# A change to a kernel

A Trainium2 kernel in Tile for eight cores. Each change is traced through the code before it is run; then its result is given, and at the end why.

## The inputs

From the reference program:

~~~python
D_MODEL = 2048
BATCH = 1
SEQ = 256
DEPTH = 1
CHUNK = 64
N_LEFT_CHUNKS = 8
BAND = (N_LEFT_CHUNKS + 1) * CHUNK
ATT_WIDTH = D_MODEL // 2
ATT_HEADS = 8
ATT_HEAD_DIM = ATT_WIDTH // ATT_HEADS
MAX_REL = 128
REL_SIZE = 2 * MAX_REL + 1
GRN_WIDTH = D_MODEL - ATT_WIDTH
GRN_HEADS = 8
GRN_KEY_DIM = GRN_WIDTH // GRN_HEADS
GRN_VAL_DIM = GRN_WIDTH // GRN_HEADS
MIX_WIDTH = ATT_WIDTH + GRN_WIDTH
IN_COLS = 3 * ATT_WIDTH + 4 * GRN_WIDTH
D_FF = -(-8 * D_MODEL // (3 * 256)) * 256
EPS = 1e-6
kernel_name = "hybrid_chunk_attn_hgrn2_block"
_drawn_inputs = setup_float32
def setup_float32(seed: int = 0) -> dict:
    key = jax.random.key(0)
    ks = jax.random.split(key, 16)
    f32 = jnp.float32
    x = jax.random.normal(ks[0], (BATCH, SEQ, D_MODEL), f32)
    norm1_gain = 1.0 + 0.02 * jax.random.normal(ks[1], (DEPTH, D_MODEL), f32)
    w_in = jax.random.normal(ks[2], (DEPTH, D_MODEL, IN_COLS), f32) * D_MODEL ** -0.5
    rel_bias = 0.1 * jax.random.normal(ks[3], (DEPTH, ATT_HEADS, REL_SIZE), f32)
    lower_bounds = 0.1 * jax.random.normal(ks[4], (DEPTH + 1, GRN_WIDTH), f32)
    grn_norm_gain = 1.0 + 0.02 * jax.random.normal(ks[5], (DEPTH, GRN_VAL_DIM), f32)
    attn_out_gain = 1.0 + 0.02 * jax.random.normal(ks[6], (DEPTH, ATT_WIDTH), f32)
    w_out = jax.random.normal(ks[7], (DEPTH, MIX_WIDTH, D_MODEL), f32) * MIX_WIDTH ** -0.5
    norm2_gain = 1.0 + 0.02 * jax.random.normal(ks[8], (DEPTH, D_MODEL), f32)
    w_gate = jax.random.normal(ks[9], (DEPTH, D_MODEL, D_FF), f32) * D_MODEL ** -0.5
    w_up = jax.random.normal(ks[10], (DEPTH, D_MODEL, D_FF), f32) * D_MODEL ** -0.5
    w_down = jax.random.normal(ks[11], (DEPTH, D_FF, D_MODEL), f32) * D_FF ** -0.5
    final_gain = 1.0 + 0.02 * jax.random.normal(ks[12], (D_MODEL,), f32)
    return {"x": x, "norm1_gain": norm1_gain, "w_in": w_in, "rel_bias": rel_bias,
            "lower_bounds": lower_bounds, "grn_norm_gain": grn_norm_gain,
            "attn_out_gain": attn_out_gain, "w_out": w_out, "norm2_gain": norm2_gain,
            "w_gate": w_gate, "w_up": w_up, "w_down": w_down, "final_gain": final_gain}
def setup_float32(seed=0):
    import zlib
    import numpy as np
    out = dict(_drawn_inputs(seed))
    spreads = {}
    factors = {'lower_bounds': 8.0,
     'grn_norm_gain': 6.814,
     'attn_out_gain': 4.566,
     'norm2_gain': 4.718,
     'final_gain': 2.903}
    for name, (base, spread) in spreads.items():
        noise = np.random.default_rng([zlib.crc32(name.encode()), seed]).standard_normal(out[name].shape)
        drawn = base * np.exp(spread * noise) if base else spread * noise
        out[name] = __import__('jax').numpy.asarray(drawn.astype(out[name].dtype))
    for name, factor in factors.items():
        out[name] = (out[name] * factor).astype(out[name].dtype)
    return out
def setup_inputs():
    return {k: jnp.asarray(v).astype(jnp.bfloat16) for k, v in setup_float32(0).items()}
~~~

## The kernel

This version passes the check below.

~~~python
import concourse.bass as bass
from concourse import mybir
BF = mybir.dt.bfloat16
F32 = mybir.dt.float32
U8 = mybir.dt.uint8
ACT = mybir.ActivationFunctionType
ALU = mybir.AluOpType
AXX = mybir.AxisListType.X
EPS = 1e-6
G8 = [list(range(8))]
A8 = ("core_a", "core_b", "hbm")
SCALE = 128 ** -0.5
SYNC = mybir.DependencyInfo(mybir.DependencyClass.Sync, mybir.DependencyReason.DATA)
def input_shard_spec():
    return {
        "rel_bias": (None, A8, None),
        "lower_bounds": (None, A8),
        "attn_out_gain": (None, A8),
        "w_out": (None, None, A8),
        "norm2_gain": (None, A8),
        "w_gate": (None, None, A8),
        "w_up": (None, None, A8),
        "w_down": (None, None, A8),
        "final_gain": (A8,),
    }
def kernel(tc, ins, outs):
    nc = tc.nc
    with tc.sbuf_pool(name="sb", bufs=1) as sb:
        with tc.manual_schedule():
            _body(tc, nc, ins, outs, sb)
def _body(tc, nc, ins, outs, sb):
    with tc.psum_pool(name="ps", bufs=1) as pp:
        _stages(tc, nc, ins, outs, sb, pp)
def _stages(tc, nc, ins, outs, sb, pp):
    turn = [0, 8]
    def bank(dt=F32, j=None):
        if j is None:
            j = 7 - turn[0] % turn[1]
            turn[0] += 1
        return pp.tile([128, 512 if dt == F32 else 1024], dt, name=f"bank{j}", tag=f"bank{j}")
    def T(name, shape, dt=BF, tag=None):
        return sb.tile(shape, dt, name=name, **({"tag": tag} if tag else {}))
    V, A, P, PE, SP = nc.vector, nc.scalar, nc.gpsimd, nc.tensor, nc.sync
    wm = T("wm", [128, 512])
    V.memset(wm[:].bitcast(F32), 0.0)
    def warm(n, wj=None):
        wb = bank(j=wj)
        for _ in range(n):
            PE.matmul(wb[:], lhsT=wm[:, 0:128], rhs=wm[:], start=True, stop=True)
    warm(5)
    inflight = []
    def load(out, in_, depth=4, after=(), eng=SP):
        i_ = eng.dma_start(out=out, in_=in_).ins
        deps = [d for d in after]
        if depth and len(inflight) >= depth:
            deps.append(inflight[-depth])
        for d in deps:
            tc.add_manual_dep(i_, d.name, SYNC, reason="load pacing")
        inflight.append(i_)
        return i_
    x = ins["x"][0]
    xs = T("xs", [128, 2, 2048])
    xsf = xs[:].rearrange("p h c -> p (h c)")
    xv = x.rearrange("(h p) c -> p h c", p=128)
    for c in range(4):
        load(xs[:, :, c * 512:(c + 1) * 512], xv[:, :, c * 512:(c + 1) * 512], depth=0)
    pid = SP.partition_id()
    par = pid % 2
    pr = pid // 2
    wv = ins["w_in"][0].rearrange("(k p) c -> p k c", p=128)
    winb = T("winb", [128, 3, 16, 256])
    win = [winb[:, r] for r in range(3)]
    wg_own = T("wgown", [128, 16, 128])
    tbase = [4096 - par * 1024, par * 1024, 5120 - par * 3072]
    qoff = [((pr + 3 - r) % 4) * 256 for r in range(3)]
    col = [SP.snap(tbase[r] + qoff[r]) for r in range(3)]
    gcol = SP.snap(pid * 128 + 6144)
    owncol = SP.snap(pid * 256)
    def load_win(r, k0, k1, **kw):
        load(win[r][:, k0:k1, :], wv[:, k0:k1, bass.ds(col[r], 256)], **kw)
    A.preload_act_table_set("natural_log_exp_and_others")
    g1r = T("g1r", [16, 128])
    A.dma_start(out=g1r[:], in_=ins["norm1_gain"][0].rearrange("(k p) -> k p", p=128))
    apid = A.partition_id()
    acol = A.snap((4096 - (apid % 2) * 1024) + ((apid // 2 + 3) % 4) * 256)
    for c in range(4):
        load(win[0][:, 4 * c:4 * c + 4, :], wv[:, 4 * c:4 * c + 4, bass.ds(acol, 256)], depth=0, eng=A)
    identf = T("identf", [128, 128], F32)
    P.memset(identf[:], 0.0)
    P.affine_select(out=identf[:], in_=identf[:], compare_op=ALU.not_equal, fill=1.0, base=0,
                    pattern=[[-1, 128]], channel_multiplier=1)
    ident = T("ident", [128, 128])
    V.tensor_copy(ident[:], identf[:])
    rext = nc.dram_tensor("rext", [512], BF)
    rb = ins["rel_bias"][0]
    P.dma_start(out=rext[0:257].rearrange("(o c) -> o c", o=1), in_=rb[0:1, 0:257])
    P.dma_start(out=rext[257:512].rearrange("(c o) -> c o", o=1), in_=rb[0:1, 256:257].broadcast_to([255, 1]))
    lbr = T("lbr", [128, 2])
    P.dma_start(out=lbr[:], in_=ins["lower_bounds"].rearrange("r p -> p r"))
    gn = T("gn", [128, 1])
    P.dma_start(out=gn[:], in_=ins["grn_norm_gain"].rearrange("o p -> p o"))
    ag = T("ag", [128, 1])
    P.dma_start(out=ag[:], in_=ins["attn_out_gain"].rearrange("o p -> p o"))
    g2 = T("g2", [128, 2])
    P.dma_start(out=g2[:], in_=ins["norm2_gain"][0].rearrange("(b p) -> p b", p=128))
    fg = T("fg", [128, 256])
    P.dma_start(out=fg[:], in_=ins["final_gain"][:].rearrange("(o c) -> o c", o=1).broadcast_to([128, 256]))
    anti = T("anti", [128, 128])
    P.memset(anti[:], 0.0)
    P.affine_select(out=anti[:], in_=anti[:], compare_op=ALU.not_equal, fill=1.0, base=-127,
                    pattern=[[1, 128]], channel_multiplier=1)
    cmf = T("cmf", [128, 128], F32)
    P.memset(cmf[:], 1.0)
    P.affine_select(out=cmf[:], in_=cmf[:], compare_op=ALU.is_ge, fill=0.0, base=0,
                    pattern=[[1, 128]], channel_multiplier=-1)
    ones = T("ones", [128, 128])
    V.memset(ones[:], 1.0)
    ones8 = T("ones8", [8, 128], F32)
    V.memset(ones8[:], 1.0)
    epsb = T("epsb", [128, 1], F32)
    V.memset(epsb[:], EPS)
    g1p = bank(BF)
    PE.transpose(g1p[:, 0:16], g1r[:], ident[0:16, 0:16])
    g1 = T("g1", [128, 16], F32)
    V.tensor_copy(g1[:], g1p[:, 0:16])
    sndb = T("sndb", [128, 3, 8, 256])
    rcvb = T("rcvb", [128, 3072], F32)
    snd = [sndb[:, 0], sndb[:, 1], sndb[:, 1]]
    rcv2 = [rcvb[:, 1024 * r:1024 * r + 1024].bitcast(BF).rearrange("p (s t) -> p s t", s=8) for r in range(2)]
    rcv = [rcv2[0], rcv2[1], rcv2[1]]
    for r in (0, 2):
        P.memset(snd[r].rearrange("p s t -> p (s t)").bitcast(F32), 0.0)
    hk = T("hk", [128, 2, 128])
    for b in range(2):
        src = rext[1 + 128 * b:1 + 128 * b + 128]
        P.dma_start(out=hk[:, b, :], in_=bass.AP(tensor=src.tensor, offset=src.offset, ap=[[1, 128], [1, 128]]))
    def rsqrt_mean(out, in_, n, tmp):
        p = out.shape[0]
        A.activation(tmp, in_, ACT.Ln, bias=epsb[0:p, :], scale=1.0 / n)
        A.activation(out, tmp, ACT.Exp, scale=-0.5)
    vpid = V.partition_id()
    vpr = vpid // 2
    vq = [V.snap(((vpr + 3 - r) % 4) * 2) for r in range(3)]
    vp0 = V.snap(((vpr + 1) % 4) * 2)
    xt = T("xt", [128, 16, 256])
    xo = T("xo", [128, 2, 2, 128], F32)
    junk = xo[:, 0].rearrange("p b t -> p (b t)").bitcast(BF)
    mx = [T(f"mx{h}", [128, 2, 128]) for h in range(2)]
    mall = [T(f"mall{h}", [128, 8, 2, 128]) for h in range(2)]
    sa = [T(f"sa{h}", [1, 128], F32) for h in range(2)]
    saall = [T(f"saall{h}", [8, 128], F32) for h in range(2)]
    x2g = [T(f"x2g{h}", [128, 2, 128]) for h in range(2)]
    h2b = T("h2b", [128, 2, 8, 2, 128])
    h2 = [h2b[:, h] for h in range(2)]
    sx = [T(f"sx{h}", [1, 128], F32) for h in range(2)]
    sxall = [T(f"sxall{h}", [8, 128], F32) for h in range(2)]
    sndf = sndb[:].rearrange("p r s t -> p (r s t)")
    ff = [sndf[:, 768 * h:768 * h + 768].rearrange("p (n t) -> p n t", n=6) for h in range(2)]
    gsb, slb, usb = [sndf[:, 1536 * i:1536 * i + 1536].bitcast(F32).rearrange("p (n t) -> p n t", n=6)
                     for i in (1, 2, 3)]
    falla = [T(f"falla{h}", [128, 8, 3, 128]) for h in range(2)]
    fallb = [T(f"fallb{h}", [128, 8, 2, 128]) for h in range(2)]
    fall5 = [mall[h][:].rearrange("p r s t -> p (r s t)")[:, 0:1152].rearrange("p (r t) -> p r t", r=9) for h in range(2)]
    fin = [T(f"fin{h}", [128, 128], F32) for h in range(2)]
    finall = [rcvb[:, 1024 * h:1024 * h + 1024].rearrange("p (r c) -> p r c", r=8) for h in range(2)]
    ssf = [T(f"ssf{h}", [128, 1], F32) for h in range(2)]
    ssall = [T(f"ssall{h}", [128, 8, 1], F32) for h in range(2)]
    wo = T("wo", [128, 16, 256])
    wov = ins["w_out"][0].rearrange("(k p) c -> p k c", p=128)
    wgu = T("wgu", [128, 16, 2, 704])
    gv = ins["w_gate"][0].rearrange("(k p) c -> p k c", p=128)
    uv = ins["w_up"][0].rearrange("(k p) c -> p k c", p=128)
    wl = xsf[:, 0:2048].rearrange("p (k c) -> p k c", k=16)
    wd = winb[:].rearrange("p r k c -> p (r k c)").rearrange("p (r b c) -> p r b c", r=8, b=6)
    dv = ins["w_down"][0].rearrange("(r q) c -> r q c", q=704)
    def load_gu(c0, c1, **kw):
        for c in range(c0, c1):
            load(wgu[:, 2 * c:2 * c + 2, 0, :], gv[:, 2 * c:2 * c + 2, :], **kw)
            load(wgu[:, 2 * c:2 * c + 2, 1, :], uv[:, 2 * c:2 * c + 2, :])
    shared = [t[:] for t in [rcvb] + mall + saall + [h2b] + sxall + ssall + falla + fallb]
    with tc.collective(replica_groups=G8, shared_outs=shared, sems=23) as cc:
        sems = list(cc.sems)
        def send(dst, src, pattern="R p f -> S p R f", a2a=False):
            s = sems.pop(0)
            kw = {"rearrange": pattern} if a2a else {"repeat": pattern}
            inc = cc.remote_dma_broadcast_einops(dst, src, remote_sem=s, **kw)
            return (s, inc, dst)
        def recv(tok):
            cc.wait_inc(tok[0], tok[1], acquire=[tok[2]])
        ss1 = T("ss1", [128, 2, 4], F32)
        pj = [None] * 3
        def proj(r, k0, k1):
            if k0 == 0:
                pj[r] = bank()
            for k in range(k0, k1):
                for b in range(2):
                    PE.matmul(pj[r][:, b * 256:(b + 1) * 256], lhsT=win[r][:, k, b * 128:(b + 1) * 128],
                              rhs=xt[:, k, :], start=(k == 0 and b == 0), stop=(k == 15), skip_group_check=True)
        for c in range(4):
            pt = bank(BF)
            ptv = pt[:].rearrange("p (k h t) -> p k h t", k=4, h=2)
            for k in range(4):
                for h in range(2):
                    cc_ = (4 * c + k) * 128
                    PE.transpose(ptv[:, k, h, :], xs[:, h, cc_:cc_ + 128], ident[:])
            V.tensor_tensor(xt[:, 4 * c:4 * c + 2, :], pt[:, 0:512].rearrange("p (k t) -> p k t", k=2),
                            g1[:, 4 * c:4 * c + 2].unsqueeze(2).broadcast_to([128, 2, 256]), op=ALU.mult)
            for k in (2, 3):
                A.activation(xt[:, 4 * c + k, :], pt[:, 256 * k:256 * k + 256], ACT.Copy,
                             scale=g1[:, 4 * c + k:4 * c + k + 1])
        for c in range(4):
            for h in range(2):
                A.activation(junk, xs[:, h, c * 512:(c + 1) * 512], ACT.Square, accum_out=ss1[:, h, c:c + 1])
        proj(0, 0, 16)
        def evac(r, rb_=None):
            src = pj[r][:].rearrange("p (b t) -> p b t", b=2)
            dst = snd[r][:, bass.ds(vq[r], 2), :]
            if rb_ is None:
                return V.tensor_copy(dst, src)
            return V.tensor_tensor(dst, src, rb_[:].unsqueeze(1).broadcast_to([128, 2, 256]), op=ALU.mult)
        for c in range(4):
            load_win(1, 4 * c, 4 * c + 4)
        for c in range(2):
            load_win(2, 4 * c, 4 * c + 4)
        e0 = evac(0)
        a0 = send(rcv[0], snd[0], "R p S f -> S p R f", a2a=True)
        for c in range(2, 4):
            load_win(2, 4 * c, 4 * c + 4, after=[e0.ins] if c == 2 else [])
        mq = T("mq", [1, 128])
        V.memset(mq[:], 0.0)
        V.memset(mq[:, 0:64], 1.0)
        mk = T("mk", [1, 128])
        V.memset(mk[:], 0.0)
        V.memset(mk[:, 64:128], -1e30)
        cm = T("cm", [128, 256], U8)
        for h in range(2):
            V.tensor_copy(cm[:, 128 * h:128 * h + 128], cmf[:])
            V.memset(cm[0:64, 128 * h + 64:128 * h + 128], 0)
        cmask = T("cmask", [128, 256], F32)
        V.memset(cmask[:], 1.0)
        for c in range(4):
            V.memset(cmask[:, 64 * c:64 * c + 1], 0.0)
        at = T("at", [128, 2, 128])
        V.memset(at[:], 0.0)
        load_wg = lambda c, **kw: load(wg_own[:, 4 * c:4 * c + 4, :], wv[:, 4 * c:4 * c + 4, bass.ds(gcol, 128)], **kw)
        proj(1, 0, 16)
        for c in range(4):
            load_wg(c)
        xown_s = T("xown_s", [128, 2, 256])
        load(xown_s[:], xv[:, :, bass.ds(owncol, 256)])
        load_wo = lambda c, **kw: load(wo[:, 4 * c:4 * c + 4, :], wov[:, 4 * c:4 * c + 4, :], **kw)
        for c in (2, 3, 0):
            load_wo(c)
        s1 = T("s1", [128, 2], F32)
        V.tensor_reduce(s1[:], ss1[:], axis=AXX, op=ALU.add)
        rs1 = T("rs1", [128, 2], F32)
        s1t = T("s1t", [128, 2], F32)
        rsqrt_mean(rs1[:], s1[:], 2048, s1t[:])
        lbe = T("lbe", [128, 4], F32)
        V.tensor_tensor(lbe[:, 0:1], lbr[:, 1:2], lbr[:, 0:1], op=ALU.subtract)
        A.activation(lbe[:, 0:1], lbe[:, 0:1], ACT.Exp)
        V.tensor_scalar(lbe[:, 0:1], lbe[:, 0:1], 1.0, None, op0=ALU.add)
        V.reciprocal(lbe[:, 1:2], lbe[:, 0:1])
        V.tensor_scalar(lbe[:, 2:3], lbe[:, 1:2], -1.0, 1.0, op0=ALU.mult, op1=ALU.add)
        gnf = T("gnf", [128, 1], F32)
        V.tensor_copy(gnf[:], gn[:])
        agf = T("agf", [128, 1], F32)
        V.tensor_copy(agf[:], ag[:])
        g2f = T("g2f", [128, 2], F32)
        V.tensor_copy(g2f[:], g2[:])
        rbp = bank()
        for h in range(2):
            PE.matmul(rbp[:, h * 128:(h + 1) * 128], lhsT=rs1[:, h:h + 1].broadcast_to([128, 128]),
                      rhs=identf[:], start=True, stop=True)
        rbc = T("rbc", [128, 256], F32)
        A.copy(rbc[:], rbp[:, 0:256])
        rbs = T("rbs", [128, 256], F32)
        A.activation(rbs[:], rbp[:, 0:256], ACT.Copy, scale=SCALE ** 0.5)
        proj(2, 0, 16)
        f32t = lambda i: xsf[:, 512 * i:512 * i + 512].bitcast(F32)
        fs, ft, kt, lf, qs, enb, qf = [f32t(i) for i in range(7)]
        fq, qr = [sndf[:, 4096 + 1024 * i:5120 + 1024 * i].bitcast(F32).rearrange("p (s t) -> p s t", s=2) for i in range(2)]
        recv(a0)
        def raw(i):
            V.tensor_tensor(qr[:, i, :], rcv[0][:, bass.ds(vp0 + i, 1), :].rearrange("p o t -> p (o t)"), rbc[:], op=ALU.mult)
            V.tensor_scalar(fq[:, i, :], qr[:, i, :], -40.0, None, op0=ALU.max)
        raw(0)
        evac(1, rbs)
        raw(1)
        A.activation(fs, fq[:, 0, :], ACT.Exp, scale=-1.0)
        A.activation(fs, fs, ACT.Ln, bias=1.0)
        A.activation(fs, fs, ACT.Exp, scale=-1.0)
        V.tensor_scalar(ft, fs, lbe[:, 2:3], lbe[:, 1:2], op0=ALU.mult, op1=ALU.add)
        A.activation(lf, ft, ACT.Ln)
        A.activation(qs, fq[:, 1, :], ACT.Exp, scale=-1.0)
        A.activation(qs, qs, ACT.Ln, bias=1.0)
        A.activation(qs, qs, ACT.Exp, scale=-1.0)
        P.tensor_scalar(kt, ft, -1.0, 1.0, op0=ALU.mult, op1=ALU.add)
        P.tensor_tensor(qf, qr[:, 1, :], qs, op=ALU.mult)
        bt = T("bt", [128, 256], F32)
        V.tensor_tensor_scan(bt[:], cmask[:], lf, 0.0, op0=ALU.mult, op1=ALU.add)
        eb = T("eb", [128, 256], F32)
        A.activation(enb, bt[:], ACT.Exp, scale=-1.0)
        A.activation(eb[:], bt[:], ACT.Exp)
        e2 = evac(2)
        a12 = send(rcv[1], snd[1], "R p S f -> S p R f", a2a=True)
        load_wo(1, after=[e2.ins])
        load_gu(0, 1)
        load(wgu[:, 2:4, 0, :], gv[:, 2:4, :])
        turn[0], turn[1] = 0, 6
        gp = bank()
        for k in range(16):
            PE.matmul(gp[:, 0:256], lhsT=wg_own[:, k, :], rhs=xt[:, k, :], start=(k == 0), stop=(k == 15))
        epid = PE.partition_id()
        pp1 = [PE.snap(((epid // 2 + 2) % 4) * 2 + i) for i in range(2)]
        pp2 = [PE.snap(((epid // 2 + 3) % 4) * 2 + i) for i in range(2)]
        kd = T("kd", [128, 256])
        V.tensor_tensor(kd[:], kt, enb, op=ALU.mult)
        qd = T("qd", [128, 256])
        V.tensor_tensor(qd[:], qf, eb[:], op=ALU.mult)
        kl = T("kl", [128, 256])
        ebl = eb[:].rearrange("p (c t) -> p c t", c=4)[:, :, 63:64]
        V.tensor_tensor(kl[:].rearrange("p (c t) -> p c t", c=4), kd[:].rearrange("p (c t) -> p c t", c=4),
                        ebl.broadcast_to([128, 4, 64]), op=ALU.mult)
        aps = bank()
        for h in range(2):
            PE.matmul(aps[:, h * 128:(h + 1) * 128], lhsT=kd[:, h * 128:(h + 1) * 128], rhs=qd[:, h * 128:(h + 1) * 128],
                      start=True, stop=True)
        klp = bank(BF)
        for h in range(2):
            PE.transpose(klp[:, h * 128:(h + 1) * 128], kl[:, h * 128:(h + 1) * 128], ident[:])
        gr = T("gr", [128, 256], F32)
        gc = T("gc", [128, 256], F32)
        gsg = T("gsg", [128, 256], F32)
        sg = T("sg", [128, 256], F32)
        V.tensor_tensor(gr[:], gp[:, 0:256], rbc[:], op=ALU.mult)
        V.tensor_scalar(gc[:], gr[:], -40.0, None, op0=ALU.max)
        klt = T("klt", [128, 2, 128])
        V.tensor_copy(klt[:].rearrange("p h k -> p (h k)"), klp[:, 0:256])
        for h in range(2):
            V.copy_predicated(at[:, h, :], cm[:, 128 * h:128 * h + 128], aps[:, 128 * h:128 * h + 128])
        A.activation(gsg[:], gc[:], ACT.Exp, scale=-1.0)
        A.activation(gsg[:], gsg[:], ACT.Ln, bias=1.0)
        scs, nms = [], []
        for h in range(2):
            sc = bank()
            for kb in range(h + 1):
                o = sc[:, kb * 128:(kb + 1) * 128]
                PE.matmul(o, lhsT=hk[:, h - kb, :], rhs=anti[:], start=(kb == 0), stop=False, skip_group_check=True)
                if kb == h:
                    PE.matmul(o, lhsT=mq[:], rhs=mk[:], start=False, stop=False, skip_group_check=True)
            scs.append(sc)
        warm(2, wj=1)
        recv(a12)
        vtp = bank(BF)
        vt = T("vt", [128, 2, 2, 128])
        vtv = vtp[:, 0:512].rearrange("p (a b c) -> p a b c", a=2, b=2)
        vi, va = vt[:, 0], vt[:, 1]
        part = lambda q, b: rcv[1][:, bass.ds(q, 1), b * 128:(b + 1) * 128].rearrange("p o t -> p (o t)")
        def values(h):
            for i in range(2):
                PE.transpose(vtv[:, i, h, :], part(pp2[i], h), ident[:])
        def values_c(h):
            A.activation(vt[:, :, h, :], vtv[:, :, h, :], ACT.Copy, scale=rs1[:, h:h + 1])
        def scores(h):
            for kb in range(h + 1):
                PE.matmul(scs[h][:, kb * 128:(kb + 1) * 128], lhsT=part(pp1[0], h), rhs=part(pp1[1], kb),
                          start=False, stop=True, skip_group_check=True)
            nm = T(f"nm{h}", [128, 1], F32)
            V.tensor_reduce(nm[:], scs[h][:, 0:128 * (h + 1)], axis=AXX, op=ALU.max, negate=True)
            nms.append(nm)
        values(0)
        values_c(0)
        A.activation(gsg[:], gsg[:], ACT.Exp, scale=-1.0)
        for h in range(2):
            hs = slice(128 * h, 128 * h + 128)
            P.tensor_tensor(sg[:, hs], gr[:, hs], gsg[:, hs], op=ALU.mult)
        scores(0)
        scores(1)
        values(1)
        pe_, rsum, rinv, pbs, pts = [], [], [], [], []
        for h in range(2):
            nk = 128 * (h + 1)
            pe_.append(T(f"pe{h}", [128, nk], F32))
            rsum.append(T(f"rsum{h}", [128, 1], F32))
            rinv.append(T(f"rinv{h}", [128, 1], F32))
            pbs.append(T(f"pb{h}", [128, nk]))
            pts.append(T(f"pt{h}", [128, nk]))
        def softexp(h):
            A.activation(pe_[h][:], scs[h][:, 0:128 * (h + 1)], ACT.Exp, bias=nms[h][:], accum_out=rsum[h][:])
        def softnorm(h):
            V.reciprocal(rinv[h][:], rsum[h][:])
            V.tensor_scalar(pbs[h][:], pe_[h][:], rinv[h][:], None, op0=ALU.mult)
        def soft_t(h):
            ptp = bank(BF, 0)
            for kb in range(h + 1):
                PE.transpose(ptp[:, kb * 128:(kb + 1) * 128], pbs[h][:, kb * 128:(kb + 1) * 128], ident[:])
            return ptp
        def soft_c(h, ptp):
            A.copy(pts[h][:], ptp[:, 0:128 * (h + 1)])
        softexp(0)
        values_c(1)
        softexp(1)
        up = [bank() for _ in range(2)]
        ub = lambda c: up[c % 2][:, (c // 2) * 128:(c // 2) * 128 + 128]
        def chunk_u(c):
            lo = 64 * (c % 2)
            PE.matmul(ub(c), lhsT=klt[lo:lo + 64, c // 2, :], rhs=vi[lo:lo + 64, c // 2, :],
                      start=True, stop=True)
        chunk_u(0)
        chunk_u(1)
        warm(1, wj=1)
        stb = [T(f"stb{c}", [128, 128]) for c in range(3)]
        stf0 = T("stf0", [128, 128], F32)
        stf1 = T("stf1", [128, 128], F32)
        sts = [None] + stb
        sqa = [T(f"sqa{h}", [128, 128]) for h in range(2)]
        sqo = [T(f"sqo{h}", [128, 128]) for h in range(2)]
        osg = [T(f"osg{h}", [128, 128], F32) for h in range(2)]
        rso = [T(f"rso{h}", [128, 128], F32) for h in range(2)]
        rst = [T(f"rst{h}", [128, 128], F32) for h in range(2)]
        V.tensor_copy(stb[0][:], ub(0))
        softnorm(0)
        V.tensor_copy(stf0[:], ub(0))
        a_sa, a_mx = [], []
        def states():
            chunk_u(2)
            V.scalar_tensor_tensor(stf1[:], in0=stf0[:], scalar=eb[:, 127:128], in1=ub(1), op0=ALU.mult, op1=ALU.add)
            V.scalar_tensor_tensor(stb[2][:], in0=stf1[:], scalar=eb[:, 191:192], in1=ub(2), op0=ALU.mult, op1=ALU.add)
            V.tensor_copy(stb[1][:], stf1[:])
        def mix(h):
            o = bank()
            PE.matmul(o[:, 0:128], lhsT=vi[:, h, :], rhs=at[:, h, :], start=True, stop=False)
            if h == 0:
                PE.matmul(o[:, 64:128], lhsT=sts[1][:], rhs=qd[:, 64:128], start=False, stop=True)
            else:
                PE.matmul(o[:, 0:64], lhsT=sts[2][:], rhs=qd[:, 128:192], start=False, stop=False)
                PE.matmul(o[:, 64:128], lhsT=sts[3][:], rhs=qd[:, 192:256], start=False, stop=True)
            A.activation(sqo[h][:], o[:, 0:128], ACT.Square)
            V.tensor_tensor(osg[h][:], o[:, 0:128], sg[:, h * 128:(h + 1) * 128], op=ALU.mult)
            if h == 0:
                states()
            ptp = soft_t(h)
            soft_c(h, ptp)
            if h == 0:
                warm(1, wj=1)
            sso = bank()
            PE.matmul(sso[:, 0:128], lhsT=ones[:], rhs=sqo[h][:], start=True, stop=True)
            rsqrt_mean(rso[h][:], sso[:, 0:128], 128, rst[h][:])
            oa = bank()
            for kb in range(h + 1):
                PE.matmul(oa[:, 0:128], lhsT=va[:, kb, :], rhs=pts[h][:, kb * 128:(kb + 1) * 128],
                          start=(kb == 0), stop=(kb == h))
            V.tensor_scalar(mx[h][:, 0, :], oa[:, 0:128], agf[:], None, op0=ALU.mult)
            A.activation(sqa[h][:], oa[:, 0:128], ACT.Square)
            V.scalar_tensor_tensor(mx[h][:, 1, :], in0=osg[h][:], scalar=gnf[:], in1=rso[h][:],
                                       op0=ALU.mult, op1=ALU.mult)
            a_mx.append(send(mall[h][:].rearrange("p r a t -> p r (a t)"), mx[h][:].rearrange("p a t -> p (a t)")))
            if h == 0:
                softnorm(1)
            warm(1, wj=1)
            o = bank()
            PE.matmul(o[0:1, 0:128], lhsT=ones[:, 0:1], rhs=sqa[h][:], start=True, stop=True)
            m = V.tensor_copy(sa[h][:], o[0:1, 0:128])
            a_sa.append(send(saall[h][:], sa[h][:], "R p f -> S (R p) f"))
            return m
        m0 = mix(0)
        m1 = mix(1)
        pxo = bank(BF, 0)
        for h in range(2):
            for b in range(2):
                PE.transpose(pxo[:, (2 * h + b) * 128:(2 * h + b + 1) * 128],
                             xown_s[:, h, b * 128:(b + 1) * 128], ident[:])
        warm(2, wj=1)
        A.copy(xo[:].rearrange("p a b t -> p (a b t)"), pxo[:, 0:512])
        gu = [(c, s_) for c in range(8) for s_ in (0, 1)]
        def load_gu2(n, **kw):
            for _ in range(n):
                c, s_ = gu.pop(0)
                load(wgu[:, 2 * c:2 * c + 2, s_, :], (gv, uv)[s_][:, 2 * c:2 * c + 2, :], **kw)
                kw.pop("after", None)
        gu.pop(0), gu.pop(0), gu.pop(0)
        load_gu2(2, after=[m1.ins])
        x2b, a_h2, a_sx, rrs = [], [], [], []
        sqx = [T(f"sqx{h}", [128, 2, 128]) for h in range(2)]
        def sum_x2(h, j):
            ssx = bank(j=j)
            for b in range(2):
                PE.matmul(ssx[0:1, 0:128], lhsT=ones[:, 0:1], rhs=sqx[h][:, b, :], start=(b == 0), stop=(b == 1))
            V.tensor_copy(sx[h][:], ssx[0:1, 0:128])
            a_sx.append(send(sxall[h][:], sx[h][:], "R p f -> S (R p) f"))
        for h in range(2):
            jb = 5 * h
            recv(a_sa[h])
            rp = bank(j=jb)
            PE.matmul(rp[:, 0:128], lhsT=ones8[:], rhs=saall[h][:], start=True, stop=True)
            ra = T(f"ra{h}", [128, 128], F32)
            rat = T(f"rat{h}", [128, 128], F32)
            rag = T(f"rag{h}", [128, 2, 128], F32, tag="rag")
            rsqrt_mean(ra[:], rp[:, 0:128], 1024, rat[:])
            for b in range(2):
                A.activation(rag[:, b, :], ra[:], ACT.Copy, scale=g2f[:, b:b + 1])
            recv(a_mx[h])
            yv = [bank(j=jb + 1 + s_)[:, 0:256].rearrange("p (b t) -> p b t", b=2) for s_ in range(2)]
            for s_ in (1, 0):
                for b in range(2):
                    for r in range(8):
                        PE.matmul(yv[s_][:, b, :], lhsT=wo[:, 8 * s_ + r, b * 128:(b + 1) * 128],
                                  rhs=mall[h][:, r, s_, :], start=(r == 0), stop=(r == 7))
                if s_ == 1:
                    rr = T(f"rr{h}", [128, 2, 128], F32, tag="rr")
                    V.tensor_tensor(rr[:], yv[1], xo[:, h], op=ALU.add)
                    rrg = T(f"rrg{h}", [128, 2, 128], F32, tag="rrg")
                    V.tensor_tensor(rrg[:], rr[:], g2f[:].unsqueeze(2).broadcast_to([128, 2, 128]), op=ALU.mult)
            tag_ = T(f"tag{h}", [128, 2, 128], F32, tag="tag")
            V.tensor_tensor(tag_[:], yv[0], rag[:], op=ALU.mult)
            xg = V.tensor_tensor(x2g[h][:], tag_[:], rrg[:], op=ALU.add)
            a_h2.append(send(h2[h].rearrange("p r a t -> p r (a t)"), x2g[h][:].rearrange("p a t -> p (a t)")))
            ta = T(f"ta{h}", [128, 2, 128], F32, tag="ta")
            V.tensor_tensor(ta[:], yv[0], ra[:].unsqueeze(1).broadcast_to([128, 2, 128]), op=ALU.mult)
            x2 = T(f"x2{h}", [128, 2, 128])
            V.tensor_tensor(x2[:], ta[:], rr[:], op=ALU.add)
            load_gu2(len(gu) if h else 1, after=[xg.ins])
            A.activation(sqx[h][:], x2[:], ACT.Square)
            x2b.append(x2)
            if h == 1:
                sum_x2(0, 5)
                warm(2, wj=4)
        r2s = [T(f"r2{h}", [128, 128], F32) for h in range(2)]
        r2t = T("r2t", [128, 128], F32)
        def rstd2(h):
            recv(a_sx[h])
            rp = bank()
            PE.matmul(rp[:, 0:128], lhsT=ones8[:], rhs=sxall[h][:], start=True, stop=True)
            rsqrt_mean(r2s[h][:], rp[:, 0:128], 2048, r2t[:])
        def glu_parts(h, j):
            c, n0, n1 = 128 * h, 0, 128
            if j == 5:
                gp_, up_, n1 = bk[5][0:64, c:c + 128], bk[5][64:128, c:c + 128], 64
            else:
                gp_, up_ = bk[j][:, c:c + 128], bk[j][:, 256 + c:384 + c]
            return (gp_, up_, r2s[h][0:n1, :]) + tuple(t_[0:n1, j, :] for t_ in (gsb, slb, usb))
        def glu_in(h, j):
            gp_, up_, rb_, gs, sl, us = glu_parts(h, j)
            V.tensor_tensor(gs, gp_, rb_, op=ALU.mult)
            A.activation(sl, gs, ACT.Silu)
            V.tensor_tensor(us, up_, rb_, op=ALU.mult)
        def glu_out(h, j):
            gp_, up_, rb_, gs, sl, us = glu_parts(h, j)
            last = V.tensor_tensor(ff[h][0:64 if j == 5 else 128, j, :], us, sl, op=ALU.mult)
            if j == 2:
                a_fa.append(send(falla[h][:].rearrange("p r a t -> p r (a t)"), ff[h][:, 0:3, :].rearrange("p a t -> p (a t)")))
            if j == 4:
                a_fb.append(send(fallb[h][:].rearrange("p r a t -> p r (a t)"), ff[h][:, 3:5, :].rearrange("p a t -> p (a t)")))
            if j == 5:
                a_f5.append([send(fall5[h][64 * b:64 * b + 64, 1 - b:9 - b, :], ff[h][0:64, 5, :]) for b in range(2)])
            return last
        def wcol(i, k):
            if i == 10:
                return wl[:, k, :]
            return wgu[:, k, i % 2, 128 * (i // 2):128 * (i // 2) + 128]
        a_fa, a_fb, a_f5 = [], [], []
        turn[1] = 2
        bk = [bank(j=j) for j in range(5)]
        def up_mm(i, k, h):
            c = (i % 2) * 256 + 128 * h
            PE.matmul(bk[i // 2][:, c:c + 128], lhsT=wcol(i, k), rhs=h2b[:, h, k // 2, k % 2, :],
                      start=(k == 0 and i % 2 == 0 and h == 0), stop=(k == 15), skip_group_check=True)
        KB, KE = 8, 14
        for k0, k1 in ((0, 6), (6, 8)):
            for h in range(2):
                if k0 == 0:
                    recv(a_h2[h])
                for k in range(k0, k1):
                    for i in range(10):
                        up_mm(i, k, h)
                    if h == 1 and k == 1:
                        sum_x2(1, 5)
        bk.append(bank(j=5))
        for c in range(8):
            V.tensor_copy(wl[:, 2 * c:2 * c + 2, :].rearrange("p k (s f) -> p k s f", s=2),
                          wgu[:, 2 * c:2 * c + 2, :, 640:704])
        def load_wd(r, **kw):
            load(wd[:, r, 0:5, :], dv[r, 0:640, :].rearrange("(b p) c -> p b c", p=128), **kw)
        for r in range(6):
            load_wd(r)
        for h in range(2):
            rstd2(h)
        A.preload_act_table_set("silu_and_others")
        for k in range(KB, KE):
            for i in range(10):
                up_mm(i, k, 0)
        for j in range(6):
            for i in ((10,) if j == 5 else (2 * j, 2 * j + 1)):
                for k in range(0 if j == 5 else KE, 16):
                    up_mm(i, k, 0)
            glu_in(0, j)
            if j > 0:
                last = glu_out(0, j - 1)
            if j == 4:
                for r in (6, 7):
                    load_wd(r, after=[last.ins] if r == 6 else [])
                for b in range(2):
                    load(wd[64 * b:64 * b + 64, 0:4, 5, :],
                         dv[:, 640:704, :].rearrange("(a b) p c -> b p a c", b=2)[b])
        glu_out(0, 5)
        for j in range(6):
            for i in ((10,) if j == 5 else (2 * j, 2 * j + 1)):
                for k in range(0 if j == 5 else KB, 16):
                    up_mm(i, k, 1)
            glu_in(1, j)
            glu_out(1, j)
        A.preload_act_table_set("natural_log_exp_and_others")
        for h in range(2):
            yd = bank()
            o = yd[:, 0:256]
            for b in range(2):
                PE.matmul(yd[:, b * 128:(b + 1) * 128], lhsT=x2b[h][:, b, :], rhs=ident[:], start=(b == 0), stop=False,
                          skip_group_check=True)
            def down(r, b):
                if b == 5:
                    l, w_ = fall5[h][:, 2 * r + 1, :], wd[:, r, 5, :]
                else:
                    l, w_ = (falla[h][:, r, b, :] if b < 3 else fallb[h][:, r, b - 3, :]), wd[:, r, b, :]
                PE.matmul(o, lhsT=l, rhs=w_, start=False, stop=(r == 3 and b == 5), skip_group_check=True)
            recv(a_fa[h])
            if h == 0:
                recv(a_fb[h])
                for r in range(8):
                    for b in range(5):
                        down(r, b)
            else:
                for r in range(8):
                    for b in range(3):
                        down(r, b)
                recv(a_fb[h])
                for r in range(8):
                    for b in range(3, 5):
                        down(r, b)
            for tok in a_f5[h]:
                recv(tok)
            for r in range(4):
                down(r, 5)
            jk = T(f"jk{h}", [128, 256], F32, tag="jk")
            A.activation(jk[:], o, ACT.Square, accum_out=ssf[h][:])
            V.tensor_tensor(fin[h][:].bitcast(BF), o, fg[:], op=ALU.mult)
            a_ss = send(ssall[h][:].rearrange("p r o -> p r o"), ssf[h][:])
            parts = ((0, 128),) if h == 0 else ((0, 64), (64, 128))
            a_fin = [send(finall[h][p0:p1], fin[h][p0:p1, :]) for p0, p1 in parts]
            recv(a_ss)
            sf = T(f"sf{h}", [128, 1], F32)
            V.tensor_reduce(sf[:], ssall[h][:].rearrange("p r o -> p (r o)"), axis=AXX, op=ALU.add)
            rf = T(f"rf{h}", [128, 1], F32)
            rft = T(f"rft{h}", [128, 1], F32)
            rsqrt_mean(rf[:], sf[:], 2048, rft[:])
            yo_ = xs[:, h, :].rearrange("p (r c) -> p r c", r=8)
            for (p0, p1), tok in zip(parts, a_fin):
                recv(tok)
                A.activation(yo_[p0:p1, 6:8, :], finall[h][p0:p1, 6:8, :].bitcast(BF), ACT.Copy, scale=rf[p0:p1, :])
                V.tensor_scalar(yo_[p0:p1, 0:6, :], finall[h][p0:p1, 0:6, :].bitcast(BF), rf[p0:p1, :], None, op0=ALU.mult)
                SP.dma_start(out=outs[0][0, h * 128 + p0:h * 128 + p1, :], in_=xs[p0:p1, h, :])
~~~

## The check

Each version is built for the chip and then run in the instruction-level simulator with its race detector on. The run must end, and the outputs must be finite and agree with the reference within bounds. A version can fail by a data race, a semaphore race, a deadlock, NaN or inf, wrong values, a read of memory that it has not written, or a refusal by the build. The simulator fills memory that was never written with NaN and refuses most reads of bytes that still belong to an earlier tile. Tile gives a tile its slot at its first write; tiles of one tag take their slots in the order in which the code first writes them, while other ready work may be reordered; a deadlock over slots is found when the kernel is built.

## Change 1, to the kernel above

~~~diff
--- before.py
+++ after.py
@@ -311,6 +311,21 @@
         gp = bank()
         for k in range(16):
             PE.matmul(gp[:, 0:256], lhsT=wg_own[:, k, :], rhs=xt[:, k, :], start=(k == 0), stop=(k == 15))
+        pxo = bank(BF, 0)
+        for h in range(2):
+            for b in range(2):
+                PE.transpose(pxo[:, (2 * h + b) * 128:(2 * h + b + 1) * 128],
+                             xown_s[:, h, b * 128:(b + 1) * 128], ident[:])
+        A.copy(xo[:].rearrange("p a b t -> p (a b t)"), pxo[:, 0:512])
+        scs, nms = [], []
+        for h in range(2):
+            sc = bank()
+            for kb in range(h + 1):
+                o = sc[:, kb * 128:(kb + 1) * 128]
+                PE.matmul(o, lhsT=hk[:, h - kb, :], rhs=anti[:], start=(kb == 0), stop=False, skip_group_check=True)
+                if kb == h:
+                    PE.matmul(o, lhsT=mq[:], rhs=mk[:], start=False, stop=False, skip_group_check=True)
+            scs.append(sc)
         epid = PE.partition_id()
         pp1 = [PE.snap(((epid // 2 + 2) % 4) * 2 + i) for i in range(2)]
         pp2 = [PE.snap(((epid // 2 + 3) % 4) * 2 + i) for i in range(2)]
@@ -341,16 +356,6 @@
             V.copy_predicated(at[:, h, :], cm[:, 128 * h:128 * h + 128], aps[:, 128 * h:128 * h + 128])
         A.activation(gsg[:], gc[:], ACT.Exp, scale=-1.0)
         A.activation(gsg[:], gsg[:], ACT.Ln, bias=1.0)
-        scs, nms = [], []
-        for h in range(2):
-            sc = bank()
-            for kb in range(h + 1):
-                o = sc[:, kb * 128:(kb + 1) * 128]
-                PE.matmul(o, lhsT=hk[:, h - kb, :], rhs=anti[:], start=(kb == 0), stop=False, skip_group_check=True)
-                if kb == h:
-                    PE.matmul(o, lhsT=mq[:], rhs=mk[:], start=False, stop=False, skip_group_check=True)
-            scs.append(sc)
-        warm(2, wj=1)
         recv(a12)
         vtp = bank(BF)
         vt = T("vt", [128, 2, 2, 128])
@@ -371,10 +376,6 @@
             nms.append(nm)
         values(0)
         values_c(0)
-        A.activation(gsg[:], gsg[:], ACT.Exp, scale=-1.0)
-        for h in range(2):
-            hs = slice(128 * h, 128 * h + 128)
-            P.tensor_tensor(sg[:, hs], gr[:, hs], gsg[:, hs], op=ALU.mult)
         scores(0)
         scores(1)
         values(1)
@@ -399,8 +400,12 @@
         def soft_c(h, ptp):
             A.copy(pts[h][:], ptp[:, 0:128 * (h + 1)])
         softexp(0)
+        A.activation(gsg[:], gsg[:], ACT.Exp, scale=-1.0)
+        for h in range(2):
+            hs = slice(128 * h, 128 * h + 128)
+            P.tensor_tensor(sg[:, hs], gr[:, hs], gsg[:, hs], op=ALU.mult)
         values_c(1)
-        softexp(1)
+        warm(1, wj=1)
         up = [bank() for _ in range(2)]
         ub = lambda c: up[c % 2][:, (c // 2) * 128:(c // 2) * 128 + 128]
         def chunk_u(c):
@@ -409,7 +414,7 @@
                       start=True, stop=True)
         chunk_u(0)
         chunk_u(1)
-        warm(1, wj=1)
+        warm(2, wj=1)
         stb = [T(f"stb{c}", [128, 128]) for c in range(3)]
         stf0 = T("stf0", [128, 128], F32)
         stf1 = T("stf1", [128, 128], F32)
@@ -423,12 +428,8 @@
         softnorm(0)
         V.tensor_copy(stf0[:], ub(0))
         a_sa, a_mx = [], []
-        def states():
-            chunk_u(2)
-            V.scalar_tensor_tensor(stf1[:], in0=stf0[:], scalar=eb[:, 127:128], in1=ub(1), op0=ALU.mult, op1=ALU.add)
-            V.scalar_tensor_tensor(stb[2][:], in0=stf1[:], scalar=eb[:, 191:192], in1=ub(2), op0=ALU.mult, op1=ALU.add)
-            V.tensor_copy(stb[1][:], stf1[:])
-        def mix(h):
+        oas, ogs = [None] * 2, [None] * 2
+        def rec_out(h):
             o = bank()
             PE.matmul(o[:, 0:128], lhsT=vi[:, h, :], rhs=at[:, h, :], start=True, stop=False)
             if h == 0:
@@ -438,41 +439,53 @@
                 PE.matmul(o[:, 64:128], lhsT=sts[3][:], rhs=qd[:, 192:256], start=False, stop=True)
             A.activation(sqo[h][:], o[:, 0:128], ACT.Square)
             V.tensor_tensor(osg[h][:], o[:, 0:128], sg[:, h * 128:(h + 1) * 128], op=ALU.mult)
-            if h == 0:
-                states()
-            ptp = soft_t(h)
-            soft_c(h, ptp)
-            if h == 0:
-                warm(1, wj=1)
+        def rec_sum(h):
             sso = bank()
             PE.matmul(sso[:, 0:128], lhsT=ones[:], rhs=sqo[h][:], start=True, stop=True)
             rsqrt_mean(rso[h][:], sso[:, 0:128], 128, rst[h][:])
+        def att_out(h):
             oa = bank()
             for kb in range(h + 1):
                 PE.matmul(oa[:, 0:128], lhsT=va[:, kb, :], rhs=pts[h][:, kb * 128:(kb + 1) * 128],
                           start=(kb == 0), stop=(kb == h))
             V.tensor_scalar(mx[h][:, 0, :], oa[:, 0:128], agf[:], None, op0=ALU.mult)
-            A.activation(sqa[h][:], oa[:, 0:128], ACT.Square)
+            oas[h] = oa
+        def att_sq(h):
+            A.activation(sqa[h][:], oas[h][:, 0:128], ACT.Square)
+        def mix_send(h):
             V.scalar_tensor_tensor(mx[h][:, 1, :], in0=osg[h][:], scalar=gnf[:], in1=rso[h][:],
-                                       op0=ALU.mult, op1=ALU.mult)
+                                   op0=ALU.mult, op1=ALU.mult)
             a_mx.append(send(mall[h][:].rearrange("p r a t -> p r (a t)"), mx[h][:].rearrange("p a t -> p (a t)")))
-            if h == 0:
-                softnorm(1)
-            warm(1, wj=1)
+        def sum_send(h):
             o = bank()
             PE.matmul(o[0:1, 0:128], lhsT=ones[:, 0:1], rhs=sqa[h][:], start=True, stop=True)
             m = V.tensor_copy(sa[h][:], o[0:1, 0:128])
             a_sa.append(send(saall[h][:], sa[h][:], "R p f -> S (R p) f"))
             return m
-        m0 = mix(0)
-        m1 = mix(1)
-        pxo = bank(BF, 0)
-        for h in range(2):
-            for b in range(2):
-                PE.transpose(pxo[:, (2 * h + b) * 128:(2 * h + b + 1) * 128],
-                             xown_s[:, h, b * 128:(b + 1) * 128], ident[:])
+        rec_out(0)
+        warm(1, wj=1)
+        soft_c(0, soft_t(0))
+        V.scalar_tensor_tensor(stf1[:], in0=stf0[:], scalar=eb[:, 127:128], in1=ub(1), op0=ALU.mult, op1=ALU.add)
+        rec_sum(0)
+        softexp(1)
+        chunk_u(2)
+        att_out(0)
+        V.scalar_tensor_tensor(stb[2][:], in0=stf1[:], scalar=eb[:, 191:192], in1=ub(2), op0=ALU.mult, op1=ALU.add)
+        mix_send(0)
+        V.tensor_copy(stb[1][:], stf1[:])
+        softnorm(1)
+        att_sq(0)
+        warm(1, wj=1)
+        rec_out(1)
+        sum_send(0)
+        soft_c(1, soft_t(1))
+        rec_sum(1)
+        warm(1, wj=1)
+        att_out(1)
+        att_sq(1)
+        mix_send(1)
         warm(2, wj=1)
-        A.copy(xo[:].rearrange("p a b t -> p (a b t)"), pxo[:, 0:512])
+        m1 = sum_send(1)
         gu = [(c, s_) for c in range(8) for s_ in (0, 1)]
         def load_gu2(n, **kw):
             for _ in range(n):
~~~

### Trace

1. The hunks, in the diff's order.
   - Hunk 1 moves two blocks to just after `gp`. One is `pxo = bank(BF, 0)` with its four transposes and `A.copy` into `xo`. The other is the `scs` loop, which makes two rotating `bank()` calls.
   - Hunk 2 removes the old `scs` block and one `warm(2, wj=1)`.
   - Hunk 3 removes the last `gsg` Exp and the `sg` products from behind `values_c(0)`.
   - Hunk 4 puts them after `softexp(0)`. It also removes `softexp(1)` after `values_c(1)` and puts a `warm(1, wj=1)` there.
   - Hunk 5 changes a `warm` count on bank 1.
   - Hunk 6 drops `states()` and splits `mix` into `rec_out`, `rec_sum`, `att_out`, `att_sq`, `mix_send` and `sum_send`.
   - Hunk 7 writes out the new order of those calls, with `softexp(1)` after `rec_sum(0)`, and drops the old `pxo` block.

2. Is the early `pxo` legal? Bank 0 last held `pj[1]`: with the initial turn of 8 the calls are warm 7, g1p 6, four `pt` at 5, 4, 3, 2, `pj[0]` 1, `pj[1]` 0, `rbp` 7 and `pj[2]` 6. `evac(1, rbs)` reads `pj[1]` earlier in the code, and nothing reads it later. `xown_s` is filled by `load(xown_s[:], ...)`, also earlier. The output is BF, matching the transposed input, and 512 BF columns fit the 1024-column tile.

3. Does `xo` collide with `junk`? `junk` is a view of `xo[:, 0]`, written only by the Square activations on the Scalar queue before `proj(0)`. The new `A.copy` into `xo` follows on the same queue and the same tile, so Tile tracks the dependency. The next access to `xo` is in the `rr` add, well after. This closes on code order with tracked dependencies.

4. Do the early `scs` matmuls read written bytes? `hk`, `anti`, `mq` and `mk` are all written before `gp`. The accumulation groups open with `start=(kb == 0)` on the first matmul of each bank, and `scores` adds to them with `start=False`. For h=1 the second column block finds its bits cleared by the first start, so its first matmul overwrites, the rule the Trainium skill gives on its PSUM page. No other start touches that bank between, provided the bank is not reassigned. That must be counted.

5. The rotating banks after `turn[0], turn[1] = 0, 6`, with j = 7 - turn % 6, in the new order:
   - turn 0: `gp`, bank 7.
   - `pxo` has an explicit j and uses no turn.
   - turn 1: `scs[0]`, bank 6.
   - turn 2: `scs[1]`, bank 5.
   - turn 3: `aps`, bank 4.
   - turn 4: `klp`, bank 3.
   - turn 5: `vtp`, bank 2.
   - turn 6: `up[0]`, bank 7.
   - turn 7: `up[1]`, bank 6.
   - turn 8: `o` of `rec_out(0)`, bank 5.
   
   Before the change the same calls gave `aps` 6, `klp` 5, `scs` 4 and 3, `vtp` 2, `up` 7 and 6, and the first `o` 5. The first `o` then replaced `klp`; now it replaces `scs[1]`.

6. Are `up[0]` and `up[1]` safe? `up[0]` replaces `gp`, whose only reader is the `gr` product on Vector, before `recv(a12)`. `up[1]` replaces `scs[0]`. Its readers are the `nm0` reduce and `softexp(0)`, both before `chunk_u(1)` in the code. `softexp(0)` waits for `nms[0]` and `scores(0)`, and neither these nor the Scalar instructions ahead of it wait for `up`, so both banks come free.

7. Is `scs[1]` finished when `rec_out(0)` first writes bank 5? Its readers are the `nm1` reduce inside `scores(1)`, and
   `A.activation(pe_[h][:], scs[h][:, 0:128 * (h + 1)], ACT.Exp, bias=nms[h][:], accum_out=rsum[h][:])` for h=1. That second read now stands at `softexp(1)`, after `rec_out(0)`, `soft_c(0, soft_t(0))`, the `stf1` step and `rec_sum(0)`. The pool has `bufs=1`, so tag `bank5` has one slot. A tile's release depends on all of its accessors, so `scs[1]` is not released until `softexp(1)` has run.

8. Can `softexp(1)` run first? The kernel is inside `tc.manual_schedule()`, so each engine's queue follows the code. On Scalar the order is `A.activation(sqo[h][:], o[:, 0:128], ACT.Square)` from `rec_out(0)`, then the `soft_c(0)` copy, then the two activations of `rsqrt_mean` in `rec_sum(0)`, then `softexp(1)`. The Square reads `o`, so it waits for the `rec_out(0)` matmuls. Those write `o` first with `PE.matmul(o[:, 0:128], lhsT=vi[:, h, :], ...)`, which needs the slot of bank 5. The slot needs `softexp(1)`. `softexp(1)` stands behind the Square on a strictly in-order queue. That is a cycle: PE matmul, slot, `softexp(1)`, Square, PE matmul.

9. Could another path break the cycle? A second chain also binds: the Tensor queue stops at that matmul, so `soft_t(0)` and the `sso` matmul behind it never issue, and the Scalar instructions between the Square and `softexp(1)` wait on those as well. Only a scheduler that hoisted `softexp(1)` over four earlier Scalar instructions would escape, and the manual schedule speaks against that. No data race arises, since the write is held for the slot and not let through early.

10. The remaining turns, briefly. `sso` of h=0 takes turn 9, bank 4 (`aps`, read by `copy_predicated` earlier). `oa` of h=0 takes bank 3 (`klp`, copied earlier to `klt`). `o` of `rec_out(1)` takes bank 2 (`vtp`, last read by `values_c(1)`, earlier). `sum_send(0)` takes bank 7, after the `stb[2]` step that reads `ub(2)`. `rec_sum(1)` takes bank 6, after `stf1` has read `ub(1)`. `att_out(1)` and `sum_send(1)` take 5 and 4. None of these has a later reader of the old tile.

11. The other moves. `sg` is written by the Pool products before `rec_out(0)` reads it. `stb[1]` and `stb[2]` are written before `rec_out(1)` uses `sts[2]` and `sts[3]`. `softnorm(1)` follows `softexp(1)`. The sends keep the order mx0, sa0, mx1, sa1, so each `sems.pop(0)` pairs as it did. `m0` is dropped and nothing uses it, while `m1` is still set before `load_gu2`.

12. Weighing: the values, semaphores and operands hold up, while one slot cycle exists on bank 5 between `scs[1]` and the `o` of `rec_out(0)`. It needs no particular timing and depends on the code order of the Scalar queue and of the `bank()` calls. The forecast is a deadlock over the bank 5 slot, to be found when the kernel is built; the doubt left is whether the scheduler may lift `softexp(1)` ahead.

Verdict before the run: it deadlocks (chance of passing: 5 in 100).

### Result

The version deadlocked.

~~~text
concourse.bass_interp.DeadlockException: Deadlock detected!
Tile bank5_566 (needed by I-567, InstMatmult from kernel.py::434) is waiting for a slot of tag 'bank5' (without tag= or offset=, a tile's tag is its name) of pool 'ps' (bufs=1); all of that tag's slots are held by bank5_478.
If the tiles on a line above must be live at the same time, raise bufs= for their tag or give some of them another tag.
Core 0, ins I-568, InstMatmult from kernel.py::436 deadlocked waiting for instruction I-567, InstMatmult from kernel.py::434 to start in instruction I-568
Core 0, ins I-569, InstActivation from kernel.py::440 deadlocked waiting for instruction I-567, InstMatmult from kernel.py::434 to complete in instruction I-569
Core 0, ins I-569, InstActivation from kernel.py::440 deadlocked waiting for instruction I-568, InstMatmult from kernel.py::436 to complete in instruction I-569
Core 0, ins I-570, InstTensorTensor from kernel.py::441 deadlocked waiting for instruction I-569, InstActivation from kernel.py::440 to complete in instruction I-570
Core 0, ins I-570, InstTensorTensor from kernel.py::441 deadlocked waiting for instruction I-568, InstMatmult from kernel.py::436 to complete in instruction I-570
Core 0, ins I-572, InstMatmult from kernel.py::49 deadlocked waiting for instruction I-568, InstMatmult from kernel.py::436 to start in instruction I-572
Core 0, ins I-574, InstMatmult from kernel.py::398 deadlocked waiting for instruction I-572, InstMatmult from kernel.py::49 to start in instruction I-574
Core 0, ins I-575, InstTensorCopy from kernel.py::401 deadlocked waiting for instruction I-574, InstMatmult from kernel.py::398 to complete in instruction I-575
Core 0, ins I-575, InstTensorCopy from kernel.py::401 deadlocked waiting for instruction I-569, InstActivation from kernel.py::440 to start in instruction I-575
Core 0, ins I-576, InstTensorScalarPtr from kernel.py::468 deadlocked waiting for instruction I-570, InstTensorTen
~~~

## Trying a fix

Steps 7 and 8 found it: bank5_566, needed by matmul I-567, is the `o` of `rec_out(0)`, and bank5_478 is `scs[1]`, whose last reader `softexp(1)` now comes later. The repair must keep both `o` and the next tile, `sso`, off bank 5, so the rotation skips one.

~~~diff
--- before.py
+++ after.py
@@ -463,4 +463,5 @@
             a_sa.append(send(saall[h][:], sa[h][:], "R p f -> S (R p) f"))
             return m
+        turn[0] += 1
         rec_out(0)
         warm(1, wj=1)
~~~

Turns 9 to 16 give banks 4, 3, 2, 7, 6, 5, 4, 3. Bank 5 then goes to `rec_sum(1)`, after `softexp(1)`; bank 7 goes to `rec_out(1)`, after the `stb[2]` step. Every other displaced tile has earlier readers only. The shifted count also swaps banks 6 and 7 for `rstd2` and `yd`, which looks harmless. The main doubt is a fault in the new order that the deadlock hid. Chance of passing: 91 in 100.

The patched version passed the check.

The run confirms that skipping one turn cures the fault: no wait was added and the new call order stands whole. It tried only all these moves together, so the slack in any single bank is not proven, and the patched version was not run on a chip. The skip gives up no part of the change. It leaves the order resting on a hand-kept count, so another `bank()` call before `rec_sum(1)` needs a recount.

## Why change 1 failed

The rule comes from the pool: with `bufs=1` a tag has one slot, and a tile's slot comes free only after its last accessor. No accessor of the old tile may therefore wait for the first write of the next tile of that tag, whether through data or by standing behind an instruction that does on an in-order queue.

Before the change `softexp(1)` preceded `mix(0)`, and the first `o` replaced `klp`, already copied to `klt`.

On a chip. The build stops while the instructions are being ordered, so no program exists and nothing reaches a chip.

The trace in hindsight. The forecast was right, and by the real cause, which steps 5, 7 and 8 carry. Recounting gives the same banks for both orders and for every turn in step 10, and the four Scalar instructions counted in step 9.

One slip is in step 1: hunk 6 only opens `rec_out`, and the other five functions are split off in hunk 7; nothing in the forecast rests on it.

The result settles the doubt in steps 9 and 12: the scheduler did not lift `softexp(1)` ahead of the Square. The message also shows step 9's second chain, the Tensor queue stopped behind the blocked matmul. The trace named no second fault, and the patched version showed none. Step 11 agrees with that version, which keeps the new call order. The banks of step 10 were not tried as counted, since the patched version shifts each of those turns by one.

To carry over. When a change reorders calls that draw from a rotating set of single-slot tags, recount which tile each call replaces, and check that no accessor of the old tile waits for the new tile, through data or behind another instruction on an in-order queue.
